# A change to a kernel

A Trainium2 kernel in Tile. Each change is traced through the code before it is run; then its result is given, and at the end why.

## The inputs

From the reference program:

~~~python
D_MODEL = 1024
BATCH = 1
SEQ = 512
DEPTH = 2
D_MIX = D_MODEL
M_WIDTH = D_MIX // 2
M_HEADDIM = 64
M_HEADS = M_WIDTH // M_HEADDIM
M_GROUPS = 2
M_HPG = M_HEADS // M_GROUPS
M_STATE = 128
M_CONV = 4
M_CHUNK = 128
M_CONV_DIM = M_WIDTH + 2 * M_GROUPS * M_STATE
M_PROJ = M_WIDTH + M_CONV_DIM + M_HEADS
S_WIDTH = D_MIX // 4
S_GROUP_CH = 16
S_GROUPS = S_WIDTH // S_GROUP_CH
S_STATE = 64
R_WIDTH = D_MIX - M_WIDTH - S_WIDTH
R_HEADDIM = 64
R_HEADS = R_WIDTH // R_HEADDIM
R_DECAY_LORA = 32
R_AAA_LORA = 32
R_GATE_LORA = 64
R_PROJ = 3 * R_WIDTH + R_DECAY_LORA + R_AAA_LORA + R_GATE_LORA
D_IN = M_PROJ + S_WIDTH + R_PROJ
D_FF = 2816
NORM_EPS = 1e-5
RWKV_GN_EPS = 64e-5
MACARON_WEIGHT = 0.5
kernel_name = 'hybrid_ssd_s5_rwkv7_macaron'
_first_inputs = setup_inputs
_narrow_inputs = setup_inputs
~~~

The reference program's inputs, by name, type and shape:

~~~text
x: float32 [1, 512, 1024]
ffn1_norm: float32 [2, 1024]
ffn1_wg: float32 [2, 1024, 2816]
ffn1_wu: float32 [2, 1024, 2816]
ffn1_wd: float32 [2, 2816, 1024]
mix_norm: float32 [2, 1024]
w_in: float32 [2, 1024, 2696]
w_out: float32 [2, 1024, 1024]
m_A_log: float32 [2, 8]
m_dt_bias: float32 [2, 8]
m_conv_w: float32 [2, 1024, 4]
m_conv_b: float32 [2, 1024]
m_D: float32 [2, 8]
m_norm_w: float32 [2, 512]
s_A_re: float32 [2, 16, 64]
s_A_im: float32 [2, 16, 64]
s_B_re: float32 [2, 16, 64, 16]
s_B_im: float32 [2, 16, 64, 16]
s_C_re: float32 [2, 16, 16, 64]
s_C_im: float32 [2, 16, 16, 64]
s_log_dt: float32 [2, 16]
s_D: float32 [2, 256]
s_glu_w: float32 [2, 256, 256]
s_glu_b: float32 [2, 256]
r_mu: float32 [2, 896]
r_w0: float32 [2, 256]
r_w2: float32 [2, 32, 256]
r_a0: float32 [2, 256]
r_a2: float32 [2, 32, 256]
r_g2: float32 [2, 64, 256]
r_k_k: float32 [2, 256]
r_k_a: float32 [2, 256]
r_r_k: float32 [2, 4, 64]
r_gn_w: float32 [2, 256]
r_gn_b: float32 [2, 256]
ffn2_norm: float32 [2, 1024]
ffn2_wg: float32 [2, 1024, 2816]
ffn2_wu: float32 [2, 1024, 2816]
ffn2_wd: float32 [2, 2816, 1024]
final_norm: float32 [1024]
~~~

## The kernel

This version passes the check below. Parts that the changes do not touch are left out, as marked.

~~~python
from contextlib import ExitStack
import numpy as np
import concourse.bass as bass
import concourse.tile as tile
from concourse import mybir
F32 = mybir.dt.float32
F32R = mybir.dt.float32r
I32 = mybir.dt.int32
AF = mybir.ActivationFunctionType
ALU = mybir.AluOpType
ADD, SUB, MUL, MAX, MIN = ALU.add, ALU.subtract, ALU.mult, ALU.max, ALU.min
PSUM = bass.MemoryType.PSUM
DRAM = bass.MemoryType.DRAM
L = 512
D = 1024
KD = D // 128
FF = 2816
KF = FF // 128
PARTS = ((0, 4), (4, 4), (8, 4), (12, 4), (16, 3), (19, 3))
EPS = 1e-5
EM = 0.6065306597126334
TAGS = {
    "x": (1024, 4), "hh": (512, 8), "hl": (512, 8),
    "raw": (1024, 3), "whi": (1024, 3), "wlo": (1024, 3),
    "rstd": (512, 1), "gain": (32, 2),
    "up": (515, 2), "tm": (512, 1), "kk": (512, 1), "sq": (512, 1), "y": (512, 1), "w": (512, 1),
    "sg": (512, 1), "g": (1024, 1), "p": (1056, 3), "kr": (512, 1), "bon": (1024, 1), "yf": (1024, 1),
    "bk": (2048, 1), "qr": (2048, 1), "bh": (2048, 1), "QG": (2048, 1), "ES": (2048, 1),
    "b0": (1024, 1), "b1": (1024, 1), "b2": (1024, 1), "b3": (1024, 1), "b4": (1024, 1), "b5": (1024, 1),
    "b6": (1024, 1),
}
BANKS = {"mm": 3, "mr": 2, "mc": 1, "ms": 2}
CB = {}
PB = {}
def constants():
# ... lines 36 to 39 left out
    parts = [
        ("ident", p == f),
        ("tri", p <= f),
        ("low", p > f),
# ... lines 44 to 62 left out
def pack(parts, where):
    o = 0
    for n, a in parts:
        where[n] = (o, a.shape[1])
        o += a.shape[1]
    return np.concatenate([a for _, a in parts], 1)
def layout(z):
    n = z["w_in"].shape[0]
    col = lambda v: v.reshape(-1, 128).T
    rep = lambda v: np.tile(v.reshape(1, -1), (128, 1))
# ... lines 73 to 108 left out
    def tiles(w):
        k, m = w.shape[1:]
        return w.reshape(n, k // 128, 128, m // 128, 128).transpose(0, 3, 2, 1, 4)
# ... lines 112 to 127 left out
class Kernel:
    def __init__(self, tc, a, out):
        self.tc, self.nc, self.a, self.out = tc, tc.nc, a, out
    def t(self, tag, shape, dt=F32):
        n, bufs = TAGS[tag]
        v = self.sb.tile([128, n], dt, tag=tag, name=tag, bufs=bufs)
        f = 1
        for s in shape[1:]:
            f *= s
        assert f <= n, (tag, shape)
        v = v[0:shape[0], 0:f]
        if len(shape) == 3:
            v = v.rearrange("p (a b) -> p a b", b=shape[2])
        elif len(shape) == 4:
            v = v.rearrange("p (a b c) -> p a b c", b=shape[2], c=shape[3])
        return v
    def x_tiles(self):
        return [q for _ in range(KD // 2) for q in (lambda x: (x[:, 0], x[:, 1]))(self.t("x", [128, 2, L]))]
    def small(self, name, shape, dt=F32):
        return self.sb.tile(list(shape), dt, tag=name, name=name, bufs=1)
    def bank(self, tag, *shape):
        v = self.ps.tile([128, 512], F32, tag=tag, name=tag, bufs=BANKS[tag])
        if not shape:
            return v
        f = 1
        for s in shape:
            f *= s
        v = v[:, 0:f]
        if len(shape) == 2:
            return v.rearrange("p (a b) -> p a b", b=shape[1])
        if len(shape) == 3:
            return v.rearrange("p (a b c) -> p a b c", b=shape[1], c=shape[2])
        return v
    def k(self, n):
        o, w = CB[n]
        return self.cst[:, o:o + w]
    def p(self, n, j=None):
        o, w = PB[n]
        return self.P[:, o:o + w] if j is None else self.P[:, o + j:o + j + 1]
    def gn(self, n, j):
        o = PB[n][0]
        return self.gains[:, o + j:o + j + 1]
    def load_w(self, src, k, m):
        nc = self.nc
        raw = self.t("raw", [128, k, m])
        hi = self.t("whi", [128, k, m], F32R)
        lo = self.t("wlo", [128, k, m], F32R)
        nc.sync.dma_start(out=raw, in_=src)
        nc.scalar.activation(out=hi, in_=raw, func=AF.Copy)
        nc.vector.tensor_tensor(out=lo, in0=raw, in1=hi.bitcast(F32), op=SUB)
        return hi, lo
    def gemm(self, ps, w, act, ks=None):
        nc = self.nc
        hi, lo = w
        last = len(act) - 1
        for k in ks or range(len(act)):
            ah, al = act[k]
            nc.tensor.matmul(out=ps, lhsT=hi[:, k], rhs=ah, start=(k == 0), stop=False)
            nc.tensor.matmul(out=ps, lhsT=hi[:, k], rhs=al, start=False, stop=False)
            nc.tensor.matmul(out=ps, lhsT=lo[:, k], rhs=ah, start=False, stop=(k == last))
    def split(self, src, hi, lo):
        self.nc.scalar.activation(out=hi, in_=src, func=AF.Copy)
        self.nc.vector.tensor_tensor(out=lo, in0=src, in1=hi.bitcast(F32), op=SUB)
    def split_h(self, src):
        hh, hl = self.t("hh", [128, L], F32R), self.t("hl", [128, L], F32R)
        self.split(src, hh, hl)
        return hh, hl
    def rsqrt(self, v, out, a):
# ... lines 196 to 201 left out
        nc.vector.tensor_tensor(out=out, in0=out, in1=a, op=MUL)
    def row_rstd(self, acc, n, out, dg, bank):
        nc = self.nc
        b = self.bank(bank, 4)
        for i in range(4):
            nc.tensor.matmul(out=b[:, i:i + 1], lhsT=acc[:, 128 * i:128 * i + 128], rhs=self.k("ones")[:, 0:1],
                             start=True, stop=True)
        v, y, a = (self.small(f"rr{bank}{q}", [128, 4]) for q in "vya")
        nc.vector.tensor_scalar(out=v, in0=b, scalar1=1.0 / n, scalar2=EPS, op0=MUL, op1=ADD)
        nc.scalar.activation(out=y, in_=v, func=AF.Ln)
        nc.scalar.activation(out=y, in_=y, func=AF.Exp, scale=-0.5)
        nc.vector.tensor_tensor(out=a, in0=y, in1=y, op=MUL)
        nc.vector.tensor_tensor(out=a, in0=a, in1=v, op=MUL)
        nc.vector.tensor_scalar(out=a, in0=a, scalar1=-0.5, scalar2=1.5, op0=MUL, op1=ADD)
        nc.vector.tensor_tensor(out=y, in0=y, in1=a, op=MUL)
        dg = dg.rearrange("p (i t) -> p i t", i=4)
        nc.vector.tensor_tensor(out=dg, in0=self.k("ident").unsqueeze(1).to_broadcast([128, 4, 128]),
                                in1=y.unsqueeze(2).to_broadcast([128, 4, 128]), op=MUL)
        b = self.bank(bank)
        nc.tensor.matmul(out=b, lhsT=self.k("ones"), rhs=dg, start=True, stop=True)
        nc.scalar.activation(out=out, in_=b, func=AF.Copy)
    def sum_squares(self, xs):
        nc = self.nc
        acc = None
        for k, x in enumerate(xs):
            sq = self.t("up", [128, L])
            nc.scalar.activation(out=sq, in_=x, func=AF.Square)
            if acc is not None:
                a2 = self.t("y" if k % 2 else "w", [128, L])
                nc.gpsimd.tensor_tensor(out=a2, in0=acc, in1=sq, op=ADD)
                sq = a2
            acc = sq
        return acc
# ... lines 235 to 241 left out
        acc = self.sum_squares(self.x)
        rstd = self.t("rstd", [128, L])
# ... lines 244 to 248 left out
        act, rstd = self.norm(gain)
        slots = [q for n in ("bk", "qr", "bh") for q in (lambda g: (g[:, 0], g[:, 1]))(self.t(n, [128, 2, 2 * L], F32R))]
        yield
        for k0, nk in PARTS:
# ... lines 253 to 273 left out
    def mix(self, i):
        nc = self.nc
        act, rstd = self.norm("nm")
        self.rstd = rstd
        xd = self.dp.tile([KD, 128, L], F32, tag="xd", name="xd")
        for k in range(KD):
            nc.sync.dma_start(out=xd[k], in_=self.x[k])
        w_in = self.a["w_in"][i]
        def u(j):
            ps = self.bank("mm")
            self.gemm(ps, self.load_w(w_in[j], KD, 128), act)
            return ps
        for ct in range(2):
            self.s5_u(u(ct), ct)
        self.rwkv_pre()
        self.rwkv_l(u(2))
        ps = self.bank("ms")
        wd = self.small("wdt", [128, KD, 8])
        wd2 = self.small("wdt2", [128, KD, 2, 8], F32R)
        nc.sync.dma_start(out=wd, in_=self.a["w_dt"][i])
        nc.scalar.activation(out=wd2[:, :, 0], in_=wd, func=AF.Copy)
        nc.vector.tensor_tensor(out=wd2[:, :, 1], in0=wd, in1=wd2[:, :, 0].bitcast(F32), op=SUB)
        for k, (ah, al) in enumerate(act):
            nc.tensor.matmul(out=ps[0:16], lhsT=wd2[:, k], rhs=ah, start=(k == 0), stop=False)
            nc.tensor.matmul(out=ps[0:16], lhsT=wd2[:, k], rhs=al, start=False, stop=(k == KD - 1))
        self.ssd_dt(ps[0:16])
        self.s5_core()
        for ct in range(2):
            self.rwkv_k(u(3 + 3 * ct), ct)
            self.rwkv_r(u(4 + 3 * ct), ct)
            self.rwkv_v(u(5 + 3 * ct), ct)
        def part(j, post):
            w = self.load_w(w_in[j], KD, 128)
            ps = self.bank("mm")
            for q in range(0, KD, 2):
                self.gemm(ps, w, act, range(q, q + 2))
                yield
            post(ps)
        def fill():
            for g in range(2):
                o = 9 + 6 * g
                for j in range(4):
                    yield from part(o + j, lambda ps: self.ssd_conv(ps, g, j))
                for j in range(2):
                    yield from part(o + 4 + j, lambda ps: self.ssd_z(ps, g, j))
                    if g == 0:
                        for c in (2 * j, 2 * j + 1):
                            self.ssd_chunk(0, c)
                            yield
                if g == 0:
                    self.ssd_gate(0)
        filler = fill()
        for _ in self.rwkv_core():
            for _ in range(3):
                next(filler, None)
        chain = self.rwkv_chain()
        for _ in filler:
            next(chain, None)
        for c in range(4):
            for _ in range(3):
                next(chain, None)
            self.ssd_chunk(1, c)
        for _ in chain:
            pass
        self.ssd_gate(1)
        ys = [None] * KD
        ys[4:6] = [self.split_h(y) for y in self.s5_out()]
        ys[0:4] = [self.split_h(y) for y in self.ssd_gain()]
        y_r = [self.rwkv_out(ct) for ct in range(2)]
        rs = self.ssd_rstd()
        ys[6:8] = [self.split_h(y) for y in y_r]
        self.x = self.x_tiles()
        for m in range(KD):
            nc.sync.dma_start(out=self.x[m], in_=xd[m])
        w_out = self.a["w_out"][i]
        for k0 in (0, 4):
            for m in range(KD):
                w = self.load_w(w_out[m, :, k0:k0 + 4], 4, 128)
                ps = self.bank("mm")
                self.gemm(ps, w, ys[k0:k0 + 4])
                if k0 == 0:
                    t = self.t("kk" if m % 2 else "sq", [128, L])
                    nc.vector.tensor_tensor(out=t, in0=ps, in1=rs, op=MUL)
                    nc.gpsimd.tensor_tensor(out=self.x[m], in0=self.x[m], in1=t, op=ADD)
                else:
                    nc.vector.tensor_tensor(out=self.x[m], in0=ps, in1=self.x[m], op=ADD)
    def rwkv_pre(self):
        nc = self.nc
        self.mu1 = self.small("mu1", [128, 7])
        nc.vector.tensor_scalar(out=self.mu1, in0=self.p("mu"), scalar1=-1.0, scalar2=1.0, op0=MUL, op1=ADD)
        self.ka1 = self.small("ka1", [128, 2])
        nc.vector.tensor_scalar(out=self.ka1, in0=self.p("ka"), scalar1=-1.0, scalar2=1.0, op0=MUL, op1=ADD)
    def shifted(self, ps, j, out):
        nc = self.nc
        up = self.t("up", [128, L + 1])
        tm = self.t("tm", [128, L])
        nc.gpsimd.memset(up[:, 0:1], 0.0)
        nc.vector.tensor_tensor(out=up[:, 1:], in0=ps, in1=self.rstd, op=MUL)
        nc.scalar.activation(out=tm, in_=up[:, 1:], func=AF.Copy, scale=self.mu1[:, j:j + 1])
        nc.vector.scalar_tensor_tensor(out=out, in0=up[:, 0:L], scalar=self.p("mu", j), in1=tm, op0=MUL, op1=ADD)
# ... lines 374 to 389 left out
        for ct in range(2):
# ... lines 391 to 407 left out
    def rwkv_k(self, ps, ct):
        nc = self.nc
        v32 = lambda a: a.rearrange("p (c t) -> p c t", t=32)
        if ct == 0:
            self.bk = self.t("bk", [128, 4, L]).rearrange("p (c q) t -> p c q t", c=2)
            self.qr = self.t("qr", [128, 4, L]).rearrange("p (c q) t -> p c q t", c=2)
            self.bh = self.t("bh", [128, 4, L]).rearrange("p (c q) t -> p c q t", c=2)
        a, Lam, iL = self.ra[:, ct], self.Lam[:, ct], self.iL[:, ct]
        bk, qr, bh = self.bk[:, ct], self.qr[:, ct], self.bh[:, ct]
        k = self.rk = self.t("kr", [128, L])
        self.shifted(ps, ct + 2, k)
        kk, sq, y, w = (self.t(n, [128, L]) for n in ("kk", "sq", "y", "w"))
        nc.scalar.activation(out=kk, in_=k, func=AF.Copy, scale=self.p("kk", ct))
        nc.scalar.activation(out=sq, in_=kk, func=AF.Square)
        b = self.bank("mr")
        nc.tensor.matmul(out=b, lhsT=self.k("blk64"), rhs=sq, start=True, stop=True)
        nc.vector.tensor_scalar(out=sq, in0=b, scalar1=1e-24, scalar2=None, op0=MAX)
        self.rsqrt(sq, y, w)
        nc.vector.tensor_tensor(out=kk, in0=kk, in1=y, op=MUL)
        nc.vector.tensor_scalar(out=w, in0=a, scalar1=self.p("ka", ct), scalar2=self.ka1[:, ct:ct + 1], op0=MUL, op1=ADD)
        nc.vector.tensor_tensor(out=k, in0=k, in1=w, op=MUL)
        nc.vector.tensor_tensor(out=v32(qr[:, 0]), in0=v32(kk), in1=Lam[:, :, 0:32], op=MUL)
        nc.gpsimd.tensor_tensor(out=kk, in0=kk, in1=a, op=MUL)
        nc.vector.tensor_tensor(out=bk[:, 0], in0=kk, in1=iL, op=MUL)
        nc.vector.tensor_tensor(out=bk[:, 1], in0=k, in1=iL, op=MUL)
        for q in range(2):
            nc.gpsimd.tensor_tensor(out=v32(bh[:, q]), in0=v32(bk[:, q]),
                                    in1=self.LC[:, ct].unsqueeze(2).to_broadcast([128, 16, 32]), op=MUL)
    def rwkv_r(self, ps, ct):
        nc = self.nc
        v32 = lambda a: a.rearrange("p (c t) -> p c t", t=32)
        if ct == 0:
            self.bon = self.t("bon", [128, 2, L])
        x = self.t("kk", [128, L])
        self.shifted(ps, ct, x)
        nc.vector.tensor_tensor(out=v32(self.qr[:, ct, 1]), in0=v32(x), in1=self.Lam[:, ct, :, 1:33], op=MUL)
        nc.vector.scalar_tensor_tensor(out=x, in0=x, scalar=self.p("rk", ct), in1=self.rk, op0=MUL, op1=MUL)
        b = self.bank("mr")
        nc.tensor.matmul(out=b, lhsT=self.k("blk64"), rhs=x, start=True, stop=True)
        nc.scalar.activation(out=self.bon[:, ct], in_=b, func=AF.Copy)
    def rwkv_v(self, ps, ct):
        if ct == 0:
            self.rv = self.t("x", [128, 2, L])
        self.shifted(ps, ct + 4, self.rv[:, ct])
        self.nc.gpsimd.tensor_tensor(out=self.bon[:, ct], in0=self.bon[:, ct], in1=self.rv[:, ct], op=MUL)
    def to_tok(self, src, out):
        nc = self.nc
        for n in range(2):
            b = self.bank("mr").rearrange("p (i c d) -> p i c d", i=2, c=2)
            for i in range(2):
                for ct in range(2):
                    o = (2 * n + i) * 128
                    nc.tensor.transpose(b[:, i, ct], src(ct)[:, o:o + 128], self.k("ident"))
            nc.scalar.activation(out=out[:, 2 * n:2 * n + 2], in_=b.rearrange("p i c (h d) -> p i (c h) d", h=2),
                                 func=AF.Copy)
    def rwkv_core(self):
        nc = self.nc
        bk, qr, bh = self.bk, self.qr, self.bh
        blk = [slice(32 * b, 32 * b + 32) for b in range(4)]
        hd = [slice(0, 64), slice(64, 128)]
        i4 = lambda a: a.rearrange("p (i h) d -> p i h d", i=4)
        vt = self.t("p", [128, 16, 64])
        self.to_tok(lambda ct: self.rv[:, ct], i4(vt))
        MB, MK = (self.t("x", [128, 16, 64]).rearrange("p j (s t) -> p j s t", s=2) for _ in range(2))
        mask = self.k("mqr").rearrange("p (s t) -> p s t", s=2).unsqueeze(1).to_broadcast([128, 8, 2, 32])
        for q, M in ((0, MB), (1, MK)):
            bs = [self.bank("mr", 8, 2, 32) for _ in range(2)]
            for i in range(4):
                for ct in range(2):
                    for b in range(4):
                        for hp in range(2):
                            o = 128 * i + 32 * b
                            nc.tensor.matmul(out=bs[hp][blk[b], 2 * i + ct], lhsT=bk[hd[hp], ct, q, o:o + 32],
                                             rhs=qr[hd[hp], ct, :, o:o + 32], start=True, stop=True)
            for hp in range(2):
                nc.vector.tensor_tensor(out=M.rearrange("p (a h) s t -> p a h s t", h=2)[:, :, hp], in0=bs[hp],
                                        in1=mask, op=MUL)
            if q == 0:
                TT, XE = (self.t("x", [128, 32, 32]).rearrange("p (s j) t -> p s j t", s=2) for _ in range(2))
                E = self.t("ES", [128, 64, 32]).rearrange("p (s j) t -> p s j t", s=4)
                T, Tt, X, E1 = TT[:, 0], TT[:, 1], XE[:, 0], XE[:, 1]
                eb = lambda n: self.k(n).unsqueeze(1).to_broadcast([128, 16, 32])
                nc.vector.tensor_tensor(out=E1, in0=MB[:, :, 0], in1=eb("e1"), op=MUL)
                for n, s in enumerate((2, 4, 8, 16)):
                    nc.gpsimd.tensor_tensor(out=E[:, n], in0=MB[:, :, 0], in1=eb(f"e{s}"), op=MUL)
                nc.vector.tensor_tensor(out=Tt, in0=eb("eye32"), in1=E1, op=SUB)
                f = lambda a: a.rearrange("p a t -> p (a t)")
                nc.vector.transpose(out=f(T), in_=f(Tt))
            yield
        def mm(lh, rh):
            b = self.bank("mr", 16, 32)
            for j in range(16):
                for s in blk:
                    nc.tensor.matmul(out=b[s, j], lhsT=lh[s, j], rhs=rh[s, j], start=True, stop=True)
            return b
        QB = self.t("QG", [128, 16, 128]).rearrange("p j (s d) -> p j s d", s=2)
        bt, kt = self.t("p", [128, 16, 64]), self.t("p", [128, 16, 64])
        tok = [lambda: self.to_tok(lambda ct: qr[:, ct, 0], i4(QB[:, :, 0])),
               lambda: self.to_tok(lambda ct: bh[:, ct, 0], i4(bt)),
               lambda: self.to_tok(lambda ct: bh[:, ct, 1], i4(kt))]
        for n in range(4):
            px = mm(E[:, n], T)
            nc.scalar.activation(out=X, in_=px, func=AF.Copy)
            if n < 3:
                tok[n]()
            yield
            if n < 3:
                p0 = mm(Tt, X)
# ... lines 516 to 529 left out
        TQ = self.t("bh", [128, 16, 128]).rearrange("p j (s d) -> p j s d", s=2)
# ... lines 531 to 540 left out
        Pm = self.t("bk", [128, 32, 64]).rearrange("p (c h) d -> p c h d", c=16)
        Gm = self.t("QG", [128, 32, 64]).rearrange("p (c h) d -> p c h d", c=16)
        S = self.t("ES", [128, 32, 64]).rearrange("p (c h) d -> p c h d", c=16)
        by_b = lambda a, b: a.rearrange("p (i b) h d -> p i b h d", b=4)[:, :, b]
        for ct in range(2):
            nc.gpsimd.tensor_tensor(out=Pm[:, :, ct], in0=self.k("eye64").unsqueeze(1).to_broadcast([128, 16, 64]),
                                    in1=self.LC[:, ct].unsqueeze(2).to_broadcast([128, 16, 64]), op=MUL)
        for bb in ((0, 1), (2, 3)):
# ... lines 549 to 557 left out
            for J in range(16):
                o, i, ct = hd[J % 2], J // 4, J // 2 % 2
                for b in bb:
                    nc.tensor.matmul(out=pb[b][o, i, ct], lhsT=kt[blk[b], J], rhs=vt[blk[b], J], start=True, stop=False)
                for b in bb:
                    nc.tensor.matmul(out=pb[b][o, i, ct], lhsT=bt[blk[b], J], rhs=TQ[blk[b], J, 1], start=False, stop=True)
            for b in bb:
                nc.scalar.activation(out=by_b(Gm, b), in_=pb[b], func=AF.Copy)
            yield
        Y1 = XE.rearrange("p s j t -> p (s j t)").rearrange("p (c t) -> p c t", c=2)
        tb = lambda a, b: a.rearrange("p (i b t) -> p i b t", b=4, t=32)[:, :, b]
        for bb in ((0, 1), (2, 3)):
            pb = {b: self.bank("mr").rearrange("p (s c i t) -> p s c i t", s=2, c=2, i=4) for b in bb}
            for J in range(16):
# ... lines 572 to 575 left out
                for b in bb:
                    nc.tensor.matmul(out=pb[b][o, 0, ct, i], lhsT=vt[blk[b], J], rhs=MK[blk[b], J, 1],
                                     start=True, stop=False)
                for b in bb:
                    nc.tensor.matmul(out=pb[b][o, 0, ct, i], lhsT=TQ[blk[b], J, 1], rhs=MB[blk[b], J, 1],
                                     start=False, stop=True)
            for b in bb:
                for ct in range(2):
                    r = tb(qr[:, ct, 1], b)
                    nc.vector.tensor_tensor(out=r, in0=pb[b][:, 1, ct], in1=r, op=ADD)
                    nc.scalar.activation(out=tb(Y1[:, ct], b), in_=pb[b][:, 0, ct], func=AF.Copy)
            yield
        self.Pm, self.Gm, self.rS, self.Y1 = Pm, Gm, S, Y1
    def rwkv_chain(self):
        nc = self.nc
        S, Pm, Gm = self.rS, self.Pm, self.Gm
        nc.gpsimd.tensor_copy(out=S[:, 1], in_=Gm[:, 0])
        for c in range(1, 15):
            if c % 4 == 1:
                pc = self.bank("mc", 4, 2, 64)
            q = pc[:, (c - 1) % 4]
            for ct in range(2):
                for o in (slice(0, 64), slice(64, 128)):
                    nc.tensor.matmul(out=q[o, ct], lhsT=Pm[o, c, ct], rhs=S[o, c, ct], start=True, stop=True)
            nc.vector.tensor_tensor(out=S[:, c + 1], in0=q, in1=Gm[:, c], op=ADD)
            yield
    def rwkv_out(self, ct):
        nc = self.nc
        S, YQ, y = self.rS, self.qr[:, ct, 1], self.Y1[:, ct]
        b = self.bank("mr")
        for c in range(1, 16):
            for o in (slice(0, 64), slice(64, 128)):
                nc.tensor.matmul(out=b[o, 32 * c:32 * c + 32], lhsT=S[o, c, ct], rhs=YQ[o, 32 * c:32 * c + 32],
                                 start=True, stop=True)
        nc.vector.tensor_tensor(out=y[:, 32:], in0=b[:, 32:], in1=y[:, 32:], op=ADD)
        b = self.bank("mr")
        nc.tensor.matmul(out=b, lhsT=self.k("blk64"), rhs=y, start=True, stop=True)
        nc.vector.scalar_tensor_tensor(out=y, in0=b, scalar=-1.0 / 64, in1=y, op0=MUL, op1=ADD)
        sq, rs, w = (self.t(n, [128, L]) for n in ("sq", "y", "w"))
        nc.scalar.activation(out=sq, in_=y, func=AF.Square)
        b = self.bank("mr")
        nc.tensor.matmul(out=b, lhsT=self.k("blk64"), rhs=sq, start=True, stop=True)
        nc.vector.tensor_scalar(out=sq, in0=b, scalar1=1.0 / 64, scalar2=64e-5, op0=MUL, op1=ADD)
        self.rsqrt(sq, rs, w)
        nc.vector.tensor_tensor(out=y, in0=y, in1=rs, op=MUL)
        nc.vector.scalar_tensor_tensor(out=y, in0=y, scalar=self.p("gw", ct), in1=self.bon[:, ct], op0=MUL, op1=ADD)
        nc.vector.scalar_tensor_tensor(out=y, in0=y, scalar=self.p("gb", ct), in1=self.rg[:, ct], op0=ADD, op1=MUL)
        return y
    def ssd_dt(self, ps):
        nc = self.nc
        d16 = self.t("w", [16, L])
        nc.vector.tensor_tensor(out=d16, in0=ps, in1=self.rstd[0:16], op=MUL)
        b = self.bank("ms", 4, 8)
        for c in range(4):
            nc.tensor.matmul(out=b[:, c], lhsT=d16[:, 128 * c:128 * c + 128], rhs=self.k("sel")[0:16],
                             start=True, stop=True)
        s3 = [128, 4, 8]
        x, e, w, dt, dA = (self.small("dt" + n, s3) for n in "xewda")
        V = nc.vector
        V.tensor_tensor(out=x, in0=b, in1=self.p("db").unsqueeze(1).to_broadcast(s3), op=ADD)
        V.tensor_scalar(out=w, in0=x, scalar1=-1.0, scalar2=None, op0=MUL)
        V.tensor_tensor(out=w, in0=x, in1=w, op=MIN)
        nc.scalar.activation(out=e, in_=w, func=AF.Exp)
        V.tensor_scalar(out=w, in0=e, scalar1=2.0, scalar2=None, op0=ADD)
        V.reciprocal(out=w, in_=w)
        V.tensor_tensor(out=e, in0=e, in1=w, op=MUL)
        V.tensor_tensor(out=w, in0=e, in1=e, op=MUL)
        f = lambda a: a.rearrange("p c h -> p (c h)")
        V.tensor_scalar(out=dt, in0=w, scalar1=2.0 / 19, scalar2=None, op0=MUL)
        for n in (17, 15, 13, 11, 9, 7, 5, 3):
            V.scalar_tensor_tensor(out=f(dt), in0=f(dt), scalar=2.0 / n, in1=f(w), op0=ADD, op1=MUL)
        V.scalar_tensor_tensor(out=f(dt), in0=f(dt), scalar=2.0, in1=f(e), op0=ADD, op1=MUL)
        V.scalar_tensor_tensor(out=f(dt), in0=f(x), scalar=0.0, in1=f(dt), op0=MAX, op1=ADD)
        ea = self.small("ea", [128, 8])
        nc.scalar.activation(out=ea, in_=self.p("al"), func=AF.Exp)
        V.scalar_tensor_tensor(out=dA, in0=dt, scalar=-1.0, in1=ea.unsqueeze(1).to_broadcast(s3), op0=MUL, op1=MUL)
        b = self.bank("ms", 3, 32)
        for n, m in enumerate(("tri", "low", "ones")):
            nc.tensor.matmul(out=b[:, n], lhsT=self.k(m), rhs=f(dA), start=True, stop=True)
        ex = self.small("ex", [128, 3, 4, 8])
        nc.scalar.activation(out=ex.rearrange("p n c h -> p n (c h)"), in_=b, func=AF.Exp)
        self.dt, self.dA, self.eA, self.dec, self.cdec = dt, dA, ex[:, 0], ex[:, 1], ex[:, 2]
    def ssd_conv(self, ps, g, j):
        nc = self.nc
        if j == 0:
            self.xs = self.t(f"b{g}", [128, 2, L])
            self.BC = self.t("b2", [128, 2, L])
        ch = (2 * g, 2 * g + 1, 4 + g, 6 + g)[j]
        x = self.xs[:, j] if j < 2 else self.BC[:, j - 2]
        up = self.t("up", [128, L + 3])
        nc.gpsimd.memset(up[:, 0:3], 0.0)
        nc.vector.tensor_tensor(out=up[:, 3:], in0=ps, in1=self.rstd, op=MUL)
        o = PB["cw"][0] + 4 * ch
        w = [self.P[:, o + q:o + q + 1] for q in range(4)]
        nc.scalar.activation(out=x, in_=up[:, 0:L], func=AF.Identity, scale=w[0], bias=self.p("cb", ch))
        for q in range(1, 4):
            nc.vector.scalar_tensor_tensor(out=x, in0=up[:, q:q + L], scalar=w[q], in1=x, op0=MUL, op1=ADD)
        nc.scalar.activation(out=x, in_=x, func=AF.Silu)
    def ssd_chunk(self, g, c):
        nc = self.nc
        s4, s2 = [128, 4, 128], [128, 4, 64]
        H = slice(4 * g, 4 * g + 4)
        tk = slice(128 * c, 128 * c + 128)
        if c == 0:
            self.ED = self.t("b3", [128, 2, 4, 128])
            self.rz = self.t("b4", [128, 2, L])
            self.XX = self.t("b5", [128, 4, 4, 64])
            self.B6 = self.t("b6", [128, 8, 128])
            self.S = self.rz[:, 1].rearrange("p (q h d) -> p q h d", q=2, h=4)
        q = c % 2
        ED, rt = self.ED[:, q], self.rz[:, 0].rearrange("p (h t) -> p h t", h=4)
        X, Xd = self.XX[:, q], self.XX[:, 2 + q]
        Bt, cb = self.B6[:, q], self.B6[:, 2 + q]
        yo = self.B6[:, 4 + 2 * q:6 + 2 * q].rearrange("p a (h d) -> p (a h) d", h=2)
        B, C = self.BC[:, 0], self.BC[:, 1]
        nc.gpsimd.tensor_tensor(out=rt, in0=self.k("tri").unsqueeze(1).to_broadcast(s4),
                                in1=self.dA[:, c, H].unsqueeze(2).to_broadcast(s4), op=MUL)
        b = self.bank("ms", 4, 128)
        nc.tensor.matmul(out=b, lhsT=self.k("low"), rhs=rt, start=True, stop=True)
        nc.scalar.activation(out=ED, in_=b, func=AF.Exp)
        b = self.bank("ms", 4, 128)
        for j in range(2):
            nc.tensor.transpose(b[:, j], self.xs[:, j, tk], self.k("ident"))
        nc.tensor.transpose(b[:, 2], B[:, tk], self.k("ident"))
        nc.tensor.matmul(out=b[:, 3], lhsT=B[:, tk], rhs=C[:, tk], start=True, stop=True)
        nc.vector.tensor_tensor(out=X, in0=b[:, 0:2].rearrange("p j (h d) -> p (j h) d", h=2),
                                in1=self.dt[:, c, H].unsqueeze(2).to_broadcast(s2), op=MUL)
        nc.vector.tensor_tensor(out=cb, in0=b[:, 3], in1=self.k("tri"), op=MUL)
        nc.vector.tensor_tensor(out=ED, in0=ED, in1=cb.unsqueeze(1).to_broadcast(s4), op=MUL)
        if c < 3:
            nc.scalar.activation(out=Bt, in_=b[:, 2], func=AF.Copy)
            nc.gpsimd.tensor_tensor(out=Xd, in0=X, in1=self.dec[:, c, H].unsqueeze(2).to_broadcast(s2), op=MUL)
        b = self.bank("ms", 2, 4, 64)
        if c:
            nc.tensor.matmul(out=b[:, 1], lhsT=C[:, tk], rhs=self.S[:, q], start=True, stop=True)
            nc.vector.tensor_tensor(out=yo, in0=b[:, 1], in1=self.eA[:, c, H].unsqueeze(2).to_broadcast(s2), op=MUL)
        if c < 3:
            nc.tensor.matmul(out=b[:, 0], lhsT=Bt, rhs=Xd, start=True, stop=True)
            Sn = self.S[:, 1 - q]
            if c == 0:
                nc.vector.tensor_copy(out=Sn, in_=b[:, 0])
            else:
                nc.gpsimd.tensor_tensor(out=Sn, in0=self.S[:, q],
                                        in1=self.cdec[:, c, H].unsqueeze(2).to_broadcast(s2), op=MUL)
                nc.vector.tensor_tensor(out=Sn, in0=b[:, 0], in1=Sn, op=ADD)
        b = self.bank("ms", 2, 128)
        for j in range(2):
            for hp in range(2):
                nc.tensor.matmul(out=b[64 * hp:64 * hp + 64, j], lhsT=X[:, 2 * j + hp], rhs=ED[:, 2 * j + hp],
                                 start=True, stop=(c == 0), skip_group_check=True)
            if c:
                nc.tensor.matmul(out=b[:, j], lhsT=yo[:, 2 * j:2 * j + 2], rhs=self.k("ident"),
                                 start=False, stop=True, skip_group_check=True)
        for j in range(2):
            x = self.xs[:, j, tk]
            nc.vector.scalar_tensor_tensor(out=x, in0=x, scalar=self.p("D", 2 * g + j), in1=b[:, j], op0=MUL, op1=ADD)
    def ssd_z(self, ps, g, j):
        nc = self.nc
        if j == 0:
            self.zz = [None, None]
        z = self.zz[j] = self.t("kr" if j else "sg", [128, L])
        nc.vector.tensor_tensor(out=z, in0=ps, in1=self.rstd, op=MUL)
        nc.scalar.activation(out=z, in_=z, func=AF.Silu)
    def ssd_gate(self, g):
        if g == 0:
            self.ym = []
        for j in range(2):
            y = self.xs[:, j]
            self.nc.vector.tensor_tensor(out=y, in0=y, in1=self.zz[j], op=MUL)
            self.ym.append(y)
    def ssd_gain(self):
        nc = self.nc
        self.macc = self.sum_squares(self.ym)
        for j, y in enumerate(self.ym):
            nc.vector.tensor_scalar(out=y, in0=y, scalar1=self.p("nw", j), scalar2=None, op0=MUL)
        return self.ym
    def ssd_rstd(self):
        rs = self.t("rstd", [128, L])
        self.row_rstd(self.macc, 512, rs, self.t("tm", [128, L]), "ms")
        return rs
    def exp_exact(self, x, out, k, r, q, ki):
        V = self.nc.vector
        V.tensor_scalar(out=k, in0=x, scalar1=1.4426950408889634, scalar2=None, op0=MUL)
        V.tensor_scalar(out=k, in0=k, scalar1=12582912.0, scalar2=None, op0=ADD)
        V.tensor_scalar(out=k, in0=k, scalar1=-12582912.0, scalar2=None, op0=ADD)
        V.scalar_tensor_tensor(out=r, in0=k, scalar=-0.693359375, in1=x, op0=MUL, op1=ADD)
        V.scalar_tensor_tensor(out=r, in0=k, scalar=2.12194440e-4, in1=r, op0=MUL, op1=ADD)
        V.tensor_scalar(out=q, in0=r, scalar1=1.0 / 5040, scalar2=None, op0=MUL)
        for f in (720, 120, 24, 6, 2, 1):
            V.scalar_tensor_tensor(out=q, in0=q, scalar=1.0 / f, in1=r, op0=ADD, op1=MUL)
        V.tensor_scalar(out=k, in0=k, scalar1=127.0, scalar2=0.0, op0=ADD, op1=MAX)
        V.tensor_scalar(out=ki, in0=k, scalar1=255.0, scalar2=8388608.0, op0=MIN, op1=MUL)
        V.scalar_tensor_tensor(out=out, in0=q, scalar=1.0, in1=ki.bitcast(F32), op0=ADD, op1=MUL)
    def s5_tables(self, i):
        nc = self.nc
        V, G = nc.vector, nc.gpsimd
# ... lines 772 to 775 left out
        def t():
            o = nxt[0]
            nxt[0] += 16
            return sm[:, o:o + 16]
        pw = (lambda a: (a[:, 0], a[:, 1]))(self.t("g", [128, 2, L]))
        v9 = lambda j: pw[j // 3][:, 144 * (j % 3):144 * (j % 3) + 144].rearrange("p (d g) -> p d g", g=16)
        PR, PI, SR, SI, NI, NR = (v9(j) for j in range(6))
        up = self.small("s5r", [128, 2, 8, 16])
        RR, RI = up[:, 0], up[:, 1]
# ... lines 785 to 864 left out
                def axpy(o, a, x, b, y):
                    G.tensor_tensor(out=o, in0=x, in1=cb(a), op=MUL)
                    G.tensor_tensor(out=b1, in0=y, in1=cb(b), op=MUL)
                    G.tensor_tensor(out=o, in0=o, in1=b1, op=ADD)
# ... lines 869 to 888 left out
                    nc.tensor.transpose(b[:, j], W[:, j].rearrange("p t h -> p (t h)"), self.k("ident"))
# ... lines 890 to 909 left out
        def square():
            cmul(co, si, co, si, c2, s2, w, w2)
            G.tensor_copy(out=co, in_=c2)
            G.tensor_copy(out=si, in_=s2)
            unit()
        unit()
        for _ in range(3):
# ... lines 917 to 929 left out
        G.tensor_copy(out=dT[:, :, 1:], in_=mag.unsqueeze(2).to_broadcast([128, 16, 63]))
        self.s5 = halves, cT, sT, dT
    def s5_u(self, ps, ct):
        nc = self.nc
        if ct == 0:
            self.ud = self.dp.tile([256, 8, 64], F32, tag="ud", name="ud")
            self.u8, self.s5z = (lambda a: (a[:, 0:16], a[:, 16:32]))(self.t("bh", [128, 32, 64]))
            self.us = self.t("x", [128, 16, 64])
        us = self.us[:, 8 * ct:8 * ct + 8]
        nc.vector.tensor_tensor(out=us.rearrange("p t c -> p c t"), in0=ps.rearrange("p (c t) -> p c t", t=8),
                                in1=self.rstd.rearrange("p (c t) -> p c t", t=8), op=MUL)
        nc.sync.dma_start(out=self.ud[128 * ct:128 * ct + 128], in_=us)
        for j in range(8):
            nc.sync.dma_start(out=self.u8[16 * j:16 * j + 16, 8 * ct:8 * ct + 8],
                              in_=self.ud[128 * ct:128 * ct + 128, j].rearrange("(g h) c -> h g c", h=16))
    def s5_core(self):
        nc = self.nc
        halves, cT, sT, dT = self.s5
        u8 = self.u8
        z = self.s5z
        z2, A1 = (lambda a: (a[:, 0:16], a[:, 16:32]))(self.t("bk", [128, 32, 64]))
        f = lambda a: a.rearrange("p g c -> p (g c)")
        for h in range(2):
            Et = halves[h][0]
            bp, bq = self.bank("ms", 8, 64), self.bank("mc", 8, 64)
            for j in range(8):
                u = u8[:, 8 * h + j]
                nc.tensor.matmul(out=bp[:, j], lhsT=Et[:, j], rhs=u, start=True, stop=True)
                nc.tensor.matmul(out=bq[0:64, j], lhsT=Et[:, j, 64:128], rhs=u, start=True, stop=True)
                nc.tensor.matmul(out=bq[64:128, j], lhsT=Et[:, j, 0:64], rhs=u, start=True, stop=True)
            g = slice(8 * h, 8 * h + 8)
            nc.vector.tensor_tensor(out=z[:, g], in0=bp, in1=cT[:, g], op=MUL)
            nc.vector.scalar_tensor_tensor(out=f(z2[:, g]), in0=f(bq), scalar=self.k("sgn"), in1=f(sT[:, g]),
                                           op0=MUL, op1=MUL)
        nc.vector.tensor_tensor(out=z, in0=z, in1=z2, op=ADD)
        nc.vector.tensor_tensor_scan(out=f(z2), data0=f(dT), data1=f(z), initial=0.0, op0=MUL, op1=ADD)
        nc.gpsimd.memset(A1[:, :, 0:1], 0.0)
        nc.gpsimd.memset(z[:, :, 0:1], 0.0)
        nc.vector.tensor_tensor(out=A1[:, :, 1:], in0=z2[:, :, 0:63], in1=cT[:, :, 0:63], op=MUL)
        nc.vector.tensor_tensor(out=z[:, :, 1:], in0=z2[:, :, 0:63], in1=sT[:, :, 0:63], op=MUL)
        yd = self.dp.tile([16, 16, 8, 64], F32, tag="yd", name="yd")
        y8 = u8
        for h in range(2):
            _, Kt, L1, L2 = halves[h]
            b = self.bank("ms", 8, 64)
            for j in range(8):
                g = 8 * h + j
                nc.tensor.matmul(out=b[:, j], lhsT=Kt[:, j], rhs=u8[:, g], start=True, stop=False)
                nc.tensor.matmul(out=b[:, j], lhsT=L1[:, j], rhs=A1[:, g], start=False, stop=False)
                nc.tensor.matmul(out=b[:, j], lhsT=L2[:, j], rhs=z[:, g], start=False, stop=True)
            nc.scalar.activation(out=y8[:, 8 * h:8 * h + 8], in_=b, func=AF.Gelu_apprx_tanh)
        for j in range(8):
            nc.sync.dma_start(out=yd[:, :, j].rearrange("g h c -> h g c"), in_=y8[16 * j:16 * j + 16])
        self.yf = (lambda a: (a[:, 0], a[:, 1]))(self.t("yf", [128, 2, L]))
        for ct in range(2):
            nc.sync.dma_start(out=self.yf[ct], in_=yd[8 * ct:8 * ct + 8].rearrange("g h t c -> (g h) (t c)"))
    def s5_out(self):
        nc = self.nc
        o = PB["glu"][0]
        bs = []
        for m in range(2):
            b = self.bank("ms")
            for k in range(2):
                q = o + 256 * k + 128 * m
                nc.tensor.matmul(out=b, lhsT=self.P[:, q:q + 128], rhs=self.yf[k], start=(k == 0), stop=(k == 1))
            bs.append(b)
        ys = []
        for m in range(2):
            sg, y = self.t("up", [128, L]), self.t("sq" if m else "w", [128, L])
            nc.scalar.activation(out=sg, in_=bs[m], func=AF.Sigmoid, bias=self.p("gl", m))
            nc.vector.tensor_tensor(out=y.rearrange("p (c t) -> p t c", t=8),
                                    in0=self.yf[m].rearrange("p (t c) -> p t c", t=8),
                                    in1=sg.rearrange("p (t c) -> p t c", t=8), op=MUL)
            ys.append(y)
        return ys
    def consts(self):
        self.cst = self.small("cst", list(self.a["cst"].shape))
        self.nc.sync.dma_start(out=self.cst, in_=self.a["cst"])
    def layer_params(self, i):
        self.gains = self.t("gain", [128, 32])
        self.nc.sync.dma_start(out=self.gains, in_=self.a["gains"][i])
    def layer_params2(self, i):
        self.P = self.sb.tile([128, self.a["par"].shape[2]], F32, tag="par", name="par", bufs=1)
        self.nc.sync.dma_start(out=self.P, in_=self.a["par"][i])
    def run(self):
        nc = self.nc
        with ExitStack() as es:
            self.sb = es.enter_context(self.tc.tile_pool(name="sb", bufs=1))
            self.ps = es.enter_context(self.tc.tile_pool(name="ps", bufs=1, space=PSUM))
            self.dp = es.enter_context(self.tc.tile_pool(name="dp", bufs=1, space=DRAM))
# ... lines 1020 to 1046 left out
def kernel(**inputs):
# ... lines 1048 to 1051 left out
    aps = {k: nc.dram_tensor(f"in_{k}", v.shape, mybir.dt.from_np(v.dtype), kind="ExternalInput").ap()
           for k, v in arrays.items()}
    out = nc.dram_tensor("out_0", (KD, 128, L), F32, kind="ExternalOutput").ap()
# ... lines 1055 to 1060 left out
~~~

## The check

Each version is built for the chip and then run in the instruction-level simulator with its race detector on. The run must end, and the outputs must be finite and agree with the reference within bounds. A version can fail by a data race, a semaphore race, a deadlock, NaN or inf, wrong values, a read of memory that it has not written, or a refusal by the build. The simulator fills memory that was never written with NaN and refuses most reads of bytes that still belong to an earlier tile. Tile gives a tile its slot at its first write; tiles of one tag take their slots in the order in which the code first writes them, while other ready work may be reordered; a deadlock over slots is found when the kernel is built. The race detector takes semaphore waits and drains, with what follows from them, as order. Queue order serves between TensorE's matmuls and transposes, except in the row-tile case below; on another engine it does not order a compute instruction's write after an earlier compute instruction's read, whatever the distance. It also counts as data races, when nothing orders them, two engines on one PSUM bank and 32-partition quadrant, reads included; two matmuls from different row tiles of one tiling mode into one bank and quadrant; and two Pool instructions in which different Q7 cores both read or both write the same 16 partitions, the cores being counted from each operand's start partition. A wait on an engine's compute instruction covers its earlier compute instructions. Most reads of SBUF or PSUM bytes last written under another tensor's name are refused, padding included.

## Change 1, to the kernel above

~~~diff
--- before.py
+++ after.py
@@ -29,6 +29,7 @@
     "b0": (1024, 1), "b1": (1024, 1), "b2": (1024, 1), "b3": (1024, 1), "b4": (1024, 1), "b5": (1024, 1),
     "b6": (1024, 1),
 }
+UNITS = {"core": [4] * 12 + [3] * 4, "chain": [2] * 4}
 BANKS = {"mm": 3, "mr": 2, "mc": 1, "ms": 2}
 CB = {}
 PB = {}
@@ -283,6 +284,7 @@
             ps = self.bank("mm")
             self.gemm(ps, self.load_w(w_in[j], KD, 128), act)
             return ps
+        self.rv = self.t("x", [128, 2, L])
         for ct in range(2):
             self.s5_u(u(ct), ct)
         self.rwkv_pre()
@@ -293,15 +295,19 @@
         nc.sync.dma_start(out=wd, in_=self.a["w_dt"][i])
         nc.scalar.activation(out=wd2[:, :, 0], in_=wd, func=AF.Copy)
         nc.vector.tensor_tensor(out=wd2[:, :, 1], in0=wd, in1=wd2[:, :, 0].bitcast(F32), op=SUB)
-        for k, (ah, al) in enumerate(act):
-            nc.tensor.matmul(out=ps[0:16], lhsT=wd2[:, k], rhs=ah, start=(k == 0), stop=False)
-            nc.tensor.matmul(out=ps[0:16], lhsT=wd2[:, k], rhs=al, start=False, stop=(k == KD - 1))
-        self.ssd_dt(ps[0:16])
-        self.s5_core()
+        s5 = self.s5_core()
         for ct in range(2):
             self.rwkv_k(u(3 + 3 * ct), ct)
+            if ct == 0:
+                next(s5)
+                for k, (ah, al) in enumerate(act):
+                    nc.tensor.matmul(out=ps[0:16], lhsT=wd2[:, k], rhs=ah, start=(k == 0), stop=False)
+                    nc.tensor.matmul(out=ps[0:16], lhsT=wd2[:, k], rhs=al, start=False, stop=(k == KD - 1))
+                self.ssd_dt(ps[0:16])
             self.rwkv_r(u(4 + 3 * ct), ct)
             self.rwkv_v(u(5 + 3 * ct), ct)
+            if ct == 0:
+                next(s5, None)
         def part(j, post):
             w = self.load_w(w_in[j], KD, 128)
             ps = self.bank("mm")
@@ -309,54 +315,73 @@
                 self.gemm(ps, w, act, range(q, q + 2))
                 yield
             post(ps)
+        self.xs = [None, None]
+        ys = [None] * KD
+        xs = []
+        w_out = self.a["w_out"][i]
+        def project(k0, nk, m):
+            if k0 == 0 and m % 2 == 0:
+                x = self.t("x", [128, 2, L])
+                for j in range(2):
+                    xs.append(x[:, j])
+                    nc.sync.dma_start(out=x[:, j], in_=xd[m + j])
+            w = self.load_w(w_out[m, :, k0:k0 + nk], nk, 128)
+            ps = self.bank("mm")
+            for q in range(0, nk, 2):
+                self.gemm(ps, w, ys[k0:k0 + nk], range(q, q + 2))
+                yield
+            nc.vector.tensor_tensor(out=xs[m], in0=ps, in1=xs[m], op=ADD)
         def fill():
-            for g in range(2):
-                o = 9 + 6 * g
-                for j in range(4):
-                    yield from part(o + j, lambda ps: self.ssd_conv(ps, g, j))
-                for j in range(2):
-                    yield from part(o + 4 + j, lambda ps: self.ssd_z(ps, g, j))
-                    if g == 0:
-                        for c in (2 * j, 2 * j + 1):
-                            self.ssd_chunk(0, c)
-                            yield
-                if g == 0:
-                    self.ssd_gate(0)
+            conv = lambda g, j: part(9 + 6 * g + j, lambda ps: self.ssd_conv(ps, g, j))
+            gate = lambda g, j: part(13 + 6 * g + j, lambda ps: self.ssd_z(ps, g, j))
+            for j in range(4):
+                yield from conv(0, j)
+            for j in range(2):
+                yield from gate(0, j)
+                self.ssd_chunk(0, j)
+                yield
+            for j in range(2):
+                yield from conv(1, j)
+                self.ssd_chunk(0, 2 + j)
+                yield
+            self.ssd_gate(0)
+            for j in range(2, 4):
+                yield from conv(1, j)
+            for j in range(2):
+                yield from gate(1, j)
+                self.ssd_chunk(1, j)
+                yield
+            for j in range(2, 4):
+                self.ssd_chunk(1, j)
+                yield
+            self.ssd_gate(1)
+            ys[4:6] = [self.split_h(y) for y in self.s5_out()]
+            yield
+            ys[0:4] = [self.split_h(y) for y in self.ssd_norm()]
+            for m in range(KD):
+                yield from project(0, 6, m)
         filler = fill()
-        for _ in self.rwkv_core():
-            for _ in range(3):
+        def some(n):
+            for _ in range(n):
                 next(filler, None)
+        core = self.rwkv_core()
+        for n in UNITS["core"]:
+            next(core)
+            some(n)
         chain = self.rwkv_chain()
+        for n in UNITS["chain"]:
+            next(core, None)
+            next(chain, None)
+            some(n)
+        for _ in chain:
+            some(1)
         for _ in filler:
-            next(chain, None)
-        for c in range(4):
-            for _ in range(3):
-                next(chain, None)
-            self.ssd_chunk(1, c)
-        for _ in chain:
             pass
-        self.ssd_gate(1)
-        ys = [None] * KD
-        ys[4:6] = [self.split_h(y) for y in self.s5_out()]
-        ys[0:4] = [self.split_h(y) for y in self.ssd_gain()]
-        y_r = [self.rwkv_out(ct) for ct in range(2)]
-        rs = self.ssd_rstd()
-        ys[6:8] = [self.split_h(y) for y in y_r]
-        self.x = self.x_tiles()
+        ys[6:8] = [self.split_h(self.rwkv_out(ct)) for ct in range(2)]
         for m in range(KD):
-            nc.sync.dma_start(out=self.x[m], in_=xd[m])
-        w_out = self.a["w_out"][i]
-        for k0 in (0, 4):
-            for m in range(KD):
-                w = self.load_w(w_out[m, :, k0:k0 + 4], 4, 128)
-                ps = self.bank("mm")
-                self.gemm(ps, w, ys[k0:k0 + 4])
-                if k0 == 0:
-                    t = self.t("kk" if m % 2 else "sq", [128, L])
-                    nc.vector.tensor_tensor(out=t, in0=ps, in1=rs, op=MUL)
-                    nc.gpsimd.tensor_tensor(out=self.x[m], in0=self.x[m], in1=t, op=ADD)
-                else:
-                    nc.vector.tensor_tensor(out=self.x[m], in0=ps, in1=self.x[m], op=ADD)
+            for _ in project(6, 2, m):
+                pass
+        self.x = xs
     def rwkv_pre(self):
         nc = self.nc
         self.mu1 = self.small("mu1", [128, 7])
@@ -446,8 +471,6 @@
         nc.tensor.matmul(out=b, lhsT=self.k("blk64"), rhs=x, start=True, stop=True)
         nc.scalar.activation(out=self.bon[:, ct], in_=b, func=AF.Copy)
     def rwkv_v(self, ps, ct):
-        if ct == 0:
-            self.rv = self.t("x", [128, 2, L])
         self.shifted(ps, ct + 4, self.rv[:, ct])
         self.nc.gpsimd.tensor_tensor(out=self.bon[:, ct], in0=self.bon[:, ct], in1=self.rv[:, ct], op=MUL)
     def to_tok(self, src, out):
@@ -466,8 +489,9 @@
         blk = [slice(32 * b, 32 * b + 32) for b in range(4)]
         hd = [slice(0, 64), slice(64, 128)]
         i4 = lambda a: a.rearrange("p (i h) d -> p i h d", i=4)
-        vt = self.t("p", [128, 16, 64])
+        bt, vt, kt = (self.t("p", [128, 16, 64]) for _ in range(3))
         self.to_tok(lambda ct: self.rv[:, ct], i4(vt))
+        TT, XE = (self.t("x", [128, 32, 32]).rearrange("p (s j) t -> p s j t", s=2) for _ in range(2))
         MB, MK = (self.t("x", [128, 16, 64]).rearrange("p j (s t) -> p j s t", s=2) for _ in range(2))
         mask = self.k("mqr").rearrange("p (s t) -> p s t", s=2).unsqueeze(1).to_broadcast([128, 8, 2, 32])
         for q, M in ((0, MB), (1, MK)):
@@ -483,7 +507,6 @@
                 nc.vector.tensor_tensor(out=M.rearrange("p (a h) s t -> p a h s t", h=2)[:, :, hp], in0=bs[hp],
                                         in1=mask, op=MUL)
             if q == 0:
-                TT, XE = (self.t("x", [128, 32, 32]).rearrange("p (s j) t -> p s j t", s=2) for _ in range(2))
                 E = self.t("ES", [128, 64, 32]).rearrange("p (s j) t -> p s j t", s=4)
                 T, Tt, X, E1 = TT[:, 0], TT[:, 1], XE[:, 0], XE[:, 1]
                 eb = lambda n: self.k(n).unsqueeze(1).to_broadcast([128, 16, 32])
@@ -501,7 +524,6 @@
                     nc.tensor.matmul(out=b[s, j], lhsT=lh[s, j], rhs=rh[s, j], start=True, stop=True)
             return b
         QB = self.t("QG", [128, 16, 128]).rearrange("p j (s d) -> p j s d", s=2)
-        bt, kt = self.t("p", [128, 16, 64]), self.t("p", [128, 16, 64])
         tok = [lambda: self.to_tok(lambda ct: qr[:, ct, 0], i4(QB[:, :, 0])),
                lambda: self.to_tok(lambda ct: bh[:, ct, 0], i4(bt)),
                lambda: self.to_tok(lambda ct: bh[:, ct, 1], i4(kt))]
@@ -564,7 +586,8 @@
             for b in bb:
                 nc.scalar.activation(out=by_b(Gm, b), in_=pb[b], func=AF.Copy)
             yield
-        Y1 = XE.rearrange("p s j t -> p (s j t)").rearrange("p (c t) -> p c t", c=2)
+        self.Pm, self.Gm, self.rS = Pm, Gm, S
+        Y1 = self.Y1 = self.t("p", [128, 2, L])
         tb = lambda a, b: a.rearrange("p (i b t) -> p i b t", b=4, t=32)[:, :, b]
         for bb in ((0, 1), (2, 3)):
             pb = {b: self.bank("mr").rearrange("p (s c i t) -> p s c i t", s=2, c=2, i=4) for b in bb}
@@ -585,7 +608,6 @@
                     nc.vector.tensor_tensor(out=r, in0=pb[b][:, 1, ct], in1=r, op=ADD)
                     nc.scalar.activation(out=tb(Y1[:, ct], b), in_=pb[b][:, 0, ct], func=AF.Copy)
             yield
-        self.Pm, self.Gm, self.rS, self.Y1 = Pm, Gm, S, Y1
     def rwkv_chain(self):
         nc = self.nc
         S, Pm, Gm = self.rS, self.Pm, self.Gm
@@ -658,10 +680,11 @@
     def ssd_conv(self, ps, g, j):
         nc = self.nc
         if j == 0:
-            self.xs = self.t(f"b{g}", [128, 2, L])
+            self.xs[g] = self.t(f"b{g}", [128, 2, L])
+        if j == 2:
             self.BC = self.t("b2", [128, 2, L])
         ch = (2 * g, 2 * g + 1, 4 + g, 6 + g)[j]
-        x = self.xs[:, j] if j < 2 else self.BC[:, j - 2]
+        x = self.xs[g][:, j] if j < 2 else self.BC[:, j - 2]
         up = self.t("up", [128, L + 3])
         nc.gpsimd.memset(up[:, 0:3], 0.0)
         nc.vector.tensor_tensor(out=up[:, 3:], in0=ps, in1=self.rstd, op=MUL)
@@ -695,7 +718,7 @@
         nc.scalar.activation(out=ED, in_=b, func=AF.Exp)
         b = self.bank("ms", 4, 128)
         for j in range(2):
-            nc.tensor.transpose(b[:, j], self.xs[:, j, tk], self.k("ident"))
+            nc.tensor.transpose(b[:, j], self.xs[g][:, j, tk], self.k("ident"))
         nc.tensor.transpose(b[:, 2], B[:, tk], self.k("ident"))
         nc.tensor.matmul(out=b[:, 3], lhsT=B[:, tk], rhs=C[:, tk], start=True, stop=True)
         nc.vector.tensor_tensor(out=X, in0=b[:, 0:2].rearrange("p j (h d) -> p (j h) d", h=2),
@@ -727,7 +750,7 @@
                 nc.tensor.matmul(out=b[:, j], lhsT=yo[:, 2 * j:2 * j + 2], rhs=self.k("ident"),
                                  start=False, stop=True, skip_group_check=True)
         for j in range(2):
-            x = self.xs[:, j, tk]
+            x = self.xs[g][:, j, tk]
             nc.vector.scalar_tensor_tensor(out=x, in0=x, scalar=self.p("D", 2 * g + j), in1=b[:, j], op0=MUL, op1=ADD)
     def ssd_z(self, ps, g, j):
         nc = self.nc
@@ -740,19 +763,17 @@
         if g == 0:
             self.ym = []
         for j in range(2):
-            y = self.xs[:, j]
+            y = self.xs[g][:, j]
             self.nc.vector.tensor_tensor(out=y, in0=y, in1=self.zz[j], op=MUL)
             self.ym.append(y)
-    def ssd_gain(self):
-        nc = self.nc
-        self.macc = self.sum_squares(self.ym)
+    def ssd_norm(self):
+        nc = self.nc
+        acc = self.sum_squares(self.ym)
+        rs = self.t("rstd", [128, L])
+        self.row_rstd(acc, 512, rs, self.t("tm", [128, L]), "ms")
         for j, y in enumerate(self.ym):
-            nc.vector.tensor_scalar(out=y, in0=y, scalar1=self.p("nw", j), scalar2=None, op0=MUL)
+            nc.vector.scalar_tensor_tensor(out=y, in0=y, scalar=self.p("nw", j), in1=rs, op0=MUL, op1=MUL)
         return self.ym
-    def ssd_rstd(self):
-        rs = self.t("rstd", [128, L])
-        self.row_rstd(self.macc, 512, rs, self.t("tm", [128, L]), "ms")
-        return rs
     def exp_exact(self, x, out, k, r, q, ki):
         V = self.nc.vector
         V.tensor_scalar(out=k, in0=x, scalar1=1.4426950408889634, scalar2=None, op0=MUL)
@@ -933,8 +954,8 @@
         nc = self.nc
         if ct == 0:
             self.ud = self.dp.tile([256, 8, 64], F32, tag="ud", name="ud")
-            self.u8, self.s5z = (lambda a: (a[:, 0:16], a[:, 16:32]))(self.t("bh", [128, 32, 64]))
-            self.us = self.t("x", [128, 16, 64])
+            self.u8 = self.t("x", [128, 16, 64])
+            self.us = self.t("bon", [128, 16, 64])
         us = self.us[:, 8 * ct:8 * ct + 8]
         nc.vector.tensor_tensor(out=us.rearrange("p t c -> p c t"), in0=ps.rearrange("p (c t) -> p c t", t=8),
                                 in1=self.rstd.rearrange("p (c t) -> p c t", t=8), op=MUL)
@@ -946,8 +967,8 @@
         nc = self.nc
         halves, cT, sT, dT = self.s5
         u8 = self.u8
-        z = self.s5z
-        z2, A1 = (lambda a: (a[:, 0:16], a[:, 16:32]))(self.t("bk", [128, 32, 64]))
+        z, z2 = self.t("x", [128, 16, 64]), self.t("x", [128, 16, 64])
+        A1 = self.t("yf", [128, 16, 64])
         f = lambda a: a.rearrange("p g c -> p (g c)")
         for h in range(2):
             Et = halves[h][0]
@@ -967,6 +988,7 @@
         nc.gpsimd.memset(z[:, :, 0:1], 0.0)
         nc.vector.tensor_tensor(out=A1[:, :, 1:], in0=z2[:, :, 0:63], in1=cT[:, :, 0:63], op=MUL)
         nc.vector.tensor_tensor(out=z[:, :, 1:], in0=z2[:, :, 0:63], in1=sT[:, :, 0:63], op=MUL)
+        yield
         yd = self.dp.tile([16, 16, 8, 64], F32, tag="yd", name="yd")
         y8 = u8
         for h in range(2):
~~~

### Trace

1. Hunks in order.
   - `UNITS` is new: 16 core entries summing to 60, then four chain entries of 2. `TAGS` and `BANKS` are unchanged.
   - In `mix`, `rv` is declared early and `s5_core` becomes a generator run in two parts. The dt matmuls move behind `rwkv_k(…, 0)`.
   - `project` replaces the output loop (tags x, raw, whi, wlo, mm). `fill` is reordered and extended.
   - In `rwkv_core`, the p tiles bt and kt and TT/XE are declared earlier. `Y1` moves from XE to tag p, and `Pm/Gm/rS` are published before the Y1 phase.
   - `self.xs` becomes a pair, and `BC` is taken at j == 2.
   - `ssd_norm` scales by `rs` before projection.
   - u8, z and z2 move to x, us to bon, A1 to yf.

2. Tag x has four slots. Does the front part need a fifth? The old residual tiles are read by the norm and by the stores to `xd`, then released. First writes follow in code order: u8 by the DMAs of `s5_u`, z and z2 in the first part of `s5_core`, and rv in `rwkv_v(…, 0)`. The early `self.rv = self.t("x", ...)` takes no slot until that write. At most four tiles are live, which the tag's four slots hold. `next(s5, None)` then finishes the readers of u8 and z. `rwkv_l` is partly left out, so an x tile held there cannot be excluded, but no printed line shows one.

3. Is every byte of the moved S5 tiles written before it is read? u8 is [128,16,64]; each ct writes 8 groups of 16 partitions and 8 columns, so both ct fill it. z and z2 are written for g = 0:8 and 8:16, then the scan writes z2. A1 gets column 0 by memset and 1:64 by the multiply. Its readers (`L1` matmuls) precede the DMAs that first write `self.yf`, so the single yf slot frees in time. us is read by the DMAs to `ud` before `bon` is first written in `rwkv_r(…, 0)`. Each [128,16,64] is 1024 elements and fits.

4. Could `s5_tables` still hold bon or yf? Its tile choices are partly left out, and both tags are now first written earlier than before. This stays open without a printed conflict. bk, qr and bh are now written before `s5_core` reads its tables. `slots` of the feed-forward part take those same tags; their order against the tables is not printed.

5. The ms tag has two banks. Does the deferred dt bank block? `ps = self.bank("ms")` is called early, but its first write is after `next(s5)`. The first S5 part uses ms for bp twice and mc for bq twice, each read by VectorE before reuse. Then ps takes one ms and `ssd_dt` uses b in the other. `act` is still live there. The `w` tile of `rwkv_k` is finished before d16. No cycle follows.

6. Filler counting. The four convs give 16 yields; the two gates with chunks give 10 (26); conv(1,0) and conv(1,1) with chunks give 10 (36); conv(1,2) and conv(1,3) give 8 (44); gates(1) with chunks give 10 (54); two chunks give 2 (56). Resumption 57 runs `ssd_gate(1)` and `s5_out`; 58 runs `ssd_norm` and starts project m=0. Each project has 3 yields, so new x tiles are first written at 58, 64, 70 and 76.

7. Does a project x tile wait on a core tile freed only later? Core groups reach 48 after twelve, then 51, 54, 57, 60. Resumption 58 thus follows the 16th `next(core)`. The core has two Gm yields and two Y1 yields at its end; its middle is partly left out. If two Y1 steps remain, MB and MK are held, but TT and XE are finished since Y1 no longer lives in XE. Resumption 64 falls in the second chain unit, after the 18th core step, and 70 comes after all four units. The slots suffice in that case, and also if the core already ended at 16. The bare `next(core)` needs at least 16 yields, and `rwkv_chain` needs `self.rS` by the 17th. The old schedule fits a core of 16: 48 filler steps, two of 50 yields left, plus 12 chain steps make the chain's 14.

8. Tag p has three slots: can Y1 get one? First writes are vt, bt, kt, then Y1. Y1's phase still reads vt, so a strict ring by first write would stall. The allocator takes from a pool of free slots, and the printed last reads of bt and kt are in the Gm loop, both finished before Y1. All four b and both ct write every 32-column block of Y1 before `rwkv_out` reads it. The earlier tables in p have their printed readers in `rwkv_k` and `rwkv_r`, before vt.

9. hh and hl, eight slots each: ys[4:6] is split at 57, after the last gate gemm over `act` was issued at about 53. ys[0:4] brings six and ys[6:8] brings eight. The projections 0:6, which read six of them, stand in the code before the last two are created. No ninth is live.

10. SSD order. `conv(1,0)` and `conv(1,1)` write b1 while chunks (0,2) and (0,3) read b0 and b2; the indexed `self.xs[g]` keeps them apart. `BC` is replaced at conv(1,2), after chunk (0,3). `self.zz` is replaced at gate(1,0), after `ssd_gate(0)` read it, so sg and kr free up. b3 to b6 are replaced at chunk (1,0). The lambdas bind g and j as arguments.

11. Tags in `ssd_norm`: the S5 outputs in w and sq are split before the running sum takes y and w. `rstd` is replaced after the last `ssd_z` read it. tm is free by then, after the last `shifted`.

12. Arithmetic of the projection: `ys[0:6]` with ranges 0–1, 2–3, 4–5 starts at k 0 and stops at 5; `ys[6:8]` starts at 0 and stops at 1. Loaded shapes are 768 and 256 elements. Only SSD columns formerly got `rs`, and only they get it now. The VectorE add takes one PSUM input. `xs[m]` comes from `xd[m]`, written by the stores and ordered by tile tracking.

13. mc and mr: the chain takes four mc banks in turn, each read by its add before replacement. The Y1 phase holds two mr banks and the chain uses none. TensorE writes and VectorE reads of one bank are serialized by Tile, as the Trainium skill's page on PSUM requires.

14. Forecast: no printed line produces a fault. The riskiest new access is the first write of Y1 in tag p, closed by the last reads of bt and kt in the Gm loop. The remaining doubt is a deadlock through tags held in left-out lines or a core step count that does not match.

Verdict before the run: it passes the check (chance of passing: 77 in 100).

### Result

The version passed the check.

## Why change 1 passed

A near version read memory that it had not written, or went out of bounds:

~~~text
RuntimeError: Attempt to read data for sbuf tensor b2_4862 (id: 584) accessed memory that's potentially conflicting with
  - b2_4075 (line 134, 
~~~

From that version to this one:

~~~diff
--- before.py
+++ after.py
@@ -316,4 +316,5 @@
                 yield
             post(ps)
+        self.xs = [None, None]
         ys = [None] * KD
         xs = []
@@ -680,8 +681,9 @@
         nc = self.nc
         if j == 0:
-            self.xs = self.t(f"b{g}", [128, 2, L])
+            self.xs[g] = self.t(f"b{g}", [128, 2, L])
+        if j == 2:
             self.BC = self.t("b2", [128, 2, L])
         ch = (2 * g, 2 * g + 1, 4 + g, 6 + g)[j]
-        x = self.xs[:, j] if j < 2 else self.BC[:, j - 2]
+        x = self.xs[g][:, j] if j < 2 else self.BC[:, j - 2]
         up = self.t("up", [128, L + 3])
         nc.gpsimd.memset(up[:, 0:3], 0.0)
@@ -717,5 +719,5 @@
         b = self.bank("ms", 4, 128)
         for j in range(2):
-            nc.tensor.transpose(b[:, j], self.xs[:, j, tk], self.k("ident"))
+            nc.tensor.transpose(b[:, j], self.xs[g][:, j, tk], self.k("ident"))
         nc.tensor.transpose(b[:, 2], B[:, tk], self.k("ident"))
         nc.tensor.matmul(out=b[:, 3], lhsT=B[:, tk], rhs=C[:, tk], start=True, stop=True)
@@ -749,5 +751,5 @@
                                  start=False, stop=True, skip_group_check=True)
         for j in range(2):
-            x = self.xs[:, j, tk]
+            x = self.xs[g][:, j, tk]
             nc.vector.scalar_tensor_tensor(out=x, in0=x, scalar=self.p("D", 2 * g + j), in1=b[:, j], op0=MUL, op1=ADD)
     def ssd_z(self, ps, g, j):
@@ -762,5 +764,5 @@
             self.ym = []
         for j in range(2):
-            y = self.xs[:, j]
+            y = self.xs[g][:, j]
             self.nc.vector.tensor_tensor(out=y, in0=y, in1=self.zz[j], op=MUL)
             self.ym.append(y)
~~~

The riskiest place is the new interleaving in `fill`. `yield from conv(1, j)` now runs before `self.ssd_chunk(0, 2 + j)`, so state for g = 1 is created while group 0 still needs its own. In the near version `ssd_conv` at `j == 0` rebound the single `self.xs` to tag b1 and also took a new `self.BC` in tag b2. The new b2 tile gets data only from conv(1, 2) and conv(1, 3), yet chunk (0, 2) already reads `self.BC[:, 0]` and `self.BC[:, 1]`. The message fits: a read of `b2_4862` met bytes of `b2_4075`, an earlier tile of tag b2 and by the code's order group 0's; the message itself names no group. The message is cut off before the reading instruction, so chunk (0, 2) is the likely reader.

Here `if j == 2:` delays the new `BC` until conv(1, 2), which the code places after chunk (0, 3) and `ssd_gate(0)`. `self.xs[g]` keeps b0 for group 0 in the transposes, the final update and the gate. Without it, chunk (0, 2) would have read group 1's x, with half 1 unwritten. That half of the fault is not named by the message (not run on its own).

The deciding rule, that most reads of bytes still belonging to an earlier tile are refused, comes from the check and the message; the binding order comes from the code.

On a chip. No chip run of this version is shown, and a pass in the simulator leaves that open.

The trace in hindsight. The forecast was right. Step 10 decided it: `self.xs[g]` keeps the groups apart, and `BC` is replaced only after chunk (0,3). Step 14 instead ranked Y1 in tag p as the riskiest access, while the near run points to b2.

Step 7 is false in "two of 50 yields left": the old `fill` gives 16 + 8 + 4 for group 0 and 24 for group 1, so 52, and 4 remain after 48. With 12 chain steps that makes 16, not "the chain's 14", so this fit proves no core length.

Steps 2, 4, 7 and 8 rested partly on left-out lines. The pass settles their open doubts for this build: tables in bon or yf, x slots, the core's step count, and Y1's slot.

To carry over. When a change interleaves one group's work with the previous group's, check every attribute that the new group's first step rebinds against the old group's remaining readers, and place each rebinding after the last of them or index it by group.
